# A change to a kernel

A Trainium2 kernel in raw Bass. Each change is traced through the code before it is run; then its result is given, and at the end why.

## The inputs

From the reference program:

~~~python
D_MODEL = 1024
BATCH = 1
SEQ = 2048
DEPTH = 1
N_META = 16
RWKV_WIDTH = D_MODEL // 2
HEAD_DIM = 64
RWKV_HEADS = RWKV_WIDTH // HEAD_DIM
W_LORA = 64
A_LORA = 64
G_LORA = 128
RWKV_PROJ = 3 * RWKV_WIDTH + W_LORA + A_LORA + G_LORA
RWKV_SPLITS = [RWKV_WIDTH, 2 * RWKV_WIDTH, 3 * RWKV_WIDTH, 3 * RWKV_WIDTH + W_LORA, 3 * RWKV_WIDTH + W_LORA + A_LORA]
GN_EPS = 64e-5
S5_WIDTH = D_MODEL // 2
S5_GROUP = 16
S5_GROUPS = S5_WIDTH // S5_GROUP
S5_STATE = 64
N_BRANCH = 2
PROJ_WIDTH = RWKV_PROJ + S5_WIDTH + N_BRANCH * D_MODEL
D_FF = 2816
CONV_W = 3
RMS_EPS = 1e-6
kernel_name = "rwkv7_s5_gated_hybrid_block"
~~~

The reference program's inputs, by name, type and shape:

~~~text
x: float32 [1, 2048, 1024]
meta_tokens: float32 [16, 1024]
norm_mix_pre: float32 [1, 1024]
norm_mix_post: float32 [1, 1024]
w_in: float32 [1, 1024, 4352]
rwkv_shift_mu: float32 [1, 1792]
rwkv_w0: float32 [1, 512]
rwkv_w_up: float32 [1, 64, 512]
rwkv_a0: float32 [1, 512]
rwkv_a_up: float32 [1, 64, 512]
rwkv_g_up: float32 [1, 128, 512]
rwkv_k_k: float32 [1, 512]
rwkv_k_a: float32 [1, 512]
rwkv_r_k: float32 [1, 8, 64]
rwkv_ln_gain: float32 [1, 512]
rwkv_ln_bias: float32 [1, 512]
rwkv_w_branch: float32 [1, 512, 1024]
s5_lambda_re: float32 [1, 32, 64]
s5_lambda_im: float32 [1, 32, 64]
s5_log_dt: float32 [1, 32]
s5_b_re: float32 [1, 32, 64, 16]
s5_b_im: float32 [1, 32, 64, 16]
s5_c_re: float32 [1, 32, 16, 64]
s5_c_im: float32 [1, 32, 16, 64]
s5_d: float32 [1, 512]
s5_w_glu: float32 [1, 512, 2048]
w_out: float32 [1, 1024, 1024]
norm_ffn_pre: float32 [1, 1024]
norm_ffn_post: float32 [1, 1024]
ffn_w_up: float32 [1, 1024, 5632]
ffn_conv_w: float32 [1, 3, 2816]
ffn_conv_b: float32 [1, 2816]
ffn_w_down: float32 [1, 2816, 1024]
~~~

## The kernel

This version passes the check below. Parts that the changes do not touch are left out, as marked.

~~~python
import math
from contextlib import ExitStack
import concourse.bass as bass
from concourse import mybir
F32 = mybir.dt.float32
F32R = mybir.dt.float32r
BF16 = mybir.dt.bfloat16
ALU = mybir.AluOpType
ACT = mybir.ActivationFunctionType
P = 128
D_MODEL, SEQ, N_META = 1024, 2048, 16
T = N_META + SEQ
# ... lines 13 to 31 left out
D_FF, CONV_W = 2816, 3
M_FF = D_FF // P
UP_COLS = 512
UP_ROW = 516
K4 = RWKV_WIDTH // P
N_BLOCKS = 6
N_TOK = T // N_BLOCKS
# ... lines 39 to 58 left out
def norm_in_projection(nc, name, sems, psum, src, gain_rows, x_hi, x_lo, weight, consts, w_tiles, mu, s5_small, s5_bc, s5_tab, s5_u, s5_y, rwkv_out, gate_out, ident, pre,
# ... lines 60 to 91 left out
    G, H, C, N = S5_GROUPS, S5_GROUP, S5_CHUNK, S5_CHUNKS
# ... lines 93 to 97 left out
    with ExitStack() as ctx:
# ... lines 99 to 144 left out
        small, pw_re, pw_im, pw_t, phase, turn_1, turn_2 = carve((16, G), (J, G), (J, G), (2, C // 2, G), (4, G), (G, C), (G, C))
        dt, rate, theta, turns, angle, quarter, mag, sine, cosine, den, coef_re, coef_im, t0, t1, t2, t3 = (small[:, j, :] for j in range(16))
# ... lines 147 to 239 left out
        def _(sp):
# ... lines 241 to 245 left out
            def store_s5(m, v):
                sp.wait_ge(evacuated, m * NB + 2 * NB if m >= SLOTS else NB + FIRST_PRODUCTS - 1 + m)
                groups = P // S5_GROUP
                for a in range(S5_CHUNK):
                    dst = s5_u[a * S5_GROUP:(a + 1) * S5_GROUP, m * groups:(m + 1) * groups, :].rearrange("h g c -> g h c")
# ... lines 251 to 302 left out
            def store_y(t, w, done):
                sp.wait_ge(y_ready, 2 * t + 1 + w + TWO)
                for a in range(C):
                    dst = s5_y[:, bass.ds(2 * H * t + H * w, H), a, :].rearrange("n h c -> h n c")
# ... lines 307 to 796 left out
        def _(dve):
# ... lines 798 to 831 left out
            own = Count(setup_own)
# ... lines 833 to 1051 left out
            def low_square(s, t, span, q, j, n, first):
                dve.wait_ge(square_hi, s + 1)
                V.tensor_tensor(lows[q][:, A_AT, 0:n], fields[q][:, A_AT, 0:n], part_hi[:, 0:n].bitcast(F32), ALU.subtract).then_inc(square_lo, 1)
            def low_rk(s, t, span, q, j, n, first):
                dve.wait_ge(rk_hi, s + 1)
                V.tensor_tensor(lows[q][:, RK_AT, 0:n], fields[q][:, RK_AT, 0:n], part_hi[:, 0:n].bitcast(F32), ALU.subtract).then_inc(rk_lo, 1)
# ... lines 1058 to 1126 left out
    def store_last_y(sp, done):
        for a in range(C):
            dst = s5_y[:, (G - 1) * H:G * H, a, :].rearrange("n h c -> h n c")
            sp.dma_start(dst, y_t[a * H:(a + 1) * H, 1, :].rearrange("h (n c) -> h n c", n=N_BLOCKS)).then_inc(done, 16)
    return store_last_y
def rwkv_chunks(nc, name, sems, psum, prep, v_dram, chunk_decay, masks_dram, bonus_dram, gate_dram, cols, y_hi, y_lo, last_roles_stored, store_last_y, last_y_stored, ident, next_loads, next_split):
    NC_, S = CHUNKS, CHUNK
# ... lines 1134 to 1145 left out
    with ExitStack() as ctx:
# ... lines 1147 to 1526 left out
        def _(dve):
# ... lines 1528 to 1532 left out
            def masks_of(n, lane):
# ... lines 1534 to 1536 left out
                for dst, gram, q_, mk in ((l_t[:, lane], 0, 0, STRICT), (grams[:, lane, GRAM_R], 0, 1, UPTO),
                                          (grams[:, lane, GRAM_A], 1, 0, STRICT), (grams[:, lane, GRAM_KR], 1, 1, UPTO)):
                    V.tensor_tensor(pairs_of(dst), gram_part(lane, gram, q_), pairs_of(wide(mk)), ALU.mult).then_inc(masked[lane], 1)
# ... lines 1540 to 1572 left out
            def norm_mean(c):
# ... lines 1574 to 1578 left out
                V.tensor_tensor(y[:], y[:], wide_stat(0), ALU.subtract).then_inc(norm_own, 1)
# ... lines 1580 to 1588 left out
            def low_part(g, lane, y_g, first, n):
                dve.wait_ge(hi_ready, g + lane + 1)
                V.tensor_tensor(y_lo[:, :, first:first + n], y_g, y_hi[:, :, first:first + n].bitcast(F32), ALU.subtract).then_inc(lo_ready, 1)
# ... lines 1592 to 1597 left out
            def step(g, mains, pres):
# ... lines 1599 to 1602 left out
                if not pres:
                    raw, hi, lo, _, hi_made, lo_made = next_split
                    for n_, part in enumerate((slice(0, 1), slice(1, 3))):
                        dve.wait_ge(hi_made, n_ + 1)
                        V.tensor_tensor(lo[:, part], raw[:, part], hi[:, part].bitcast(F32), ALU.subtract).then_inc(lo_made, 1)
# ... lines 1608 to 1656 left out
        def _(act):
# ... lines 1658 to 1715 left out
            def step(g, parity, mains, pres):
# ... lines 1717 to 1721 left out
                if not pres:
                    raw, hi, _, loaded, hi_made, _ = next_split
                    act.wait_ge(loaded, 16)
                    for part in (slice(0, 1), slice(1, 3)):
                        A.activation(hi[:, part], raw[:, part], ACT.Copy).then_inc(hi_made, 1)
# ... lines 1727 to 1789 left out
        def _(pool):
            G = nc.gpsimd
# ... lines 1792 to 1807 left out
            def gained(g, parity):
# ... lines 1809 to 1816 left out
                G.tensor_tensor(y_lo[:, :, at_cols], y_g, y_hi[:, :, at_cols].bitcast(F32), ALU.subtract).then_inc(lo_ready, 1)
# ... lines 1818 to 1833 left out
def branch_mix(nc, block, name, sems, psum, buffers, ya_hi, ya_lo, a_first, yb_dram, w_tiles, gates, mix_out, weight, gate, raw_own, weight_loaded, gate_a_loaded,
# ... lines 1835 to 1843 left out
    with ExitStack() as ctx:
        y_hi, y_lo, w_hi, w_lo, sig, mixed = buffers
        raw = (raw_own[:], mixed[:, 1, 0:K4 * N_TOK].rearrange("p (k t) -> p k t", k=K4))
# ... lines 1847 to 1871 left out
        def _(sp):
            for u in range(SLOTS):
                sp.sem_inc(stored[u], 16)
            def load_activations(n):
                if n >= 2:
                    sp.wait_ge(act_split_lo, (n - 1) * K4)
                sp.dma_start(raw[n % 2], yb_dram[n].rearrange("(k p) a c -> p k (a c)", p=P)).then_inc(act_loaded[n % 2], 16)
# ... lines 1879 to 1959 left out
        def _(act):
# ... lines 1961 to 1968 left out
            def split_activations(n):
                act.wait_ge(act_loaded[n % 2], 16 * (n // 2) + 16)
                for k in range(K4):
                    nc.scalar.activation(by_place(y_hi, k, n), place_first(raw[n % 2][:, k, :]), ACT.Copy).then_inc(act_split_hi, 1)
# ... lines 1973 to 1994 left out
        def _(dve):
# ... lines 1996 to 1999 left out
            def split(m, u):
                if isinstance(m, int) and m >= KD:
                    return
                for (j, lo), (_, hi), (_, raw_part) in zip(pieces(w_lo[:, u]), pieces(w_hi[:, u]), pieces(weight)):
                    dve.wait_ge(split_hi, PIECES * m + j + 1)
                    nc.vector.tensor_tensor(lo, raw_part, hi.bitcast(F32), ALU.subtract).then_inc(split_lo, 1)
            def split_activations(n):
                for k in range(K4):
                    dve.wait_ge(act_split_hi, n * K4 + k + 1)
                    nc.vector.tensor_tensor(by_place(y_lo, k, n), place_first(raw[n % 2][:, k, :]), by_place(y_hi, k, n).bitcast(F32), ALU.subtract).then_inc(act_split_lo, 1)
            def tile(m, i, u):
# ... lines 2011 to 2019 left out
                for n in range(NB):
# ... lines 2021 to 2033 left out
                    if isinstance(m, int) and m == KD - 1:
                        for k in NEXT_SPLITS.get(n, ()):
                            dve.wait_ge(next_w_hi_done, k + 1)
                            nc.vector.tensor_tensor(next_w_lo[:, k, :], next_w_raw[:, k, :], next_w_hi[:, k, :].bitcast(F32), ALU.subtract).then_inc(next_w_lo_done, 1)
                        if n == NEXT_ACTS_AT:
                            dve.wait_ge(next_acts_hi, 1)
                            nc.vector.tensor_tensor(next_a_lo[:, 0], next_a_raw, next_a_hi[:, 0].bitcast(F32), ALU.subtract).then_inc(next_acts_lo, 1)
# ... lines 2041 to 2044 left out
def token_projection(nc, name, sems, psum, acts, first_col, w_dram, k_tiles, passes, gain, residual, out, out_first, meta_tile, next_norm=None, early=None, begun=None):
# ... lines 2046 to 2059 left out
    row_squares_done, row_std_ready, row_rstd_ready, row_normed, turned, turned_out, next_stored, next_loaded, first_summed = sems(name + "_next", [
        "row_squares_done", "row_std_ready", "row_rstd_ready", "row_normed", "turned", "turned_out", ("next_stored", 2), "next_loaded", "first_summed"])
    with ExitStack() as ctx:
# ... lines 2063 to 2079 left out
        if next_norm:
            next_x, next_first, next_gain, ident, next_loads = next_norm
# ... lines 2082 to 2088 left out
        def raw_of(part, k):
            if part:
                spare = [rows[:, u, :] for u in range(SLOTS)] + [gains[:]]
                return ring(k % NEXT_RAW) if k % NEXT_RAW < RAW else spare[k % NEXT_RAW - RAW]
            spare = [sums[:, j, :] for j in range(k_tiles - RAW)]
            return ring(k) if k < RAW else spare[k - RAW]
# ... lines 2095 to 2120 left out
        def _(sp):
# ... lines 2122 to 2131 left out
            def store(r, u, n, token):
                sp.wait_ge(finished, r + (1 + SLOTS))
                total = flat(sums[:, bass.ds(r, 1), :]) if passes > 1 else sums[0:n, u, :]
                sp.dma_start(out[bass.ds(token + out_first, n), :], total).then_inc(stored[u], 16)
            def load_weights(part, first, last):
                for k in range(first, last):
# ... lines 2138 to 2141 left out
                    sp.dma_start(raw_of(part, k), w_dram[part * k_tiles + k]).then_inc(weight_loaded[part * k_tiles + k], 16)
# ... lines 2143 to 2166 left out
            def load_first(r):
                sp.wait_ge(next_stored[r % SLOTS], 16 * (r // SLOTS) + 32)
                at = CONV_W - 1 + r * P % UP_COLS
                for quarter, k in ((0, 0), (2, K4)) if r < UP_COLS // P else ((1, 0), (3, K4)):
                    sp.dma_start(next_first[quarter][:, :, at:at + P], next_x[r, :, k:k + K4]).then_inc(next_loaded, 16)
# ... lines 2172 to 2200 left out
            if next_norm:
                store_next(TILES - 1, 1)
                sp.wait_ge(next_loaded, 16 * 4 * (UP_COLS // P))
# ... lines 2204 to 2236 left out
        def _(act):
# ... lines 2238 to 2240 left out
            for part in range(passes):
# ... lines 2242 to 2250 left out
                def finish(s, r, u, i, n, token, part=part):
# ... lines 2252 to 2256 left out
                    if passes > 1:
                        act.wait_ge(summed, r + 1)
                        total = flat(sums[:, bass.ds(r, 1), :])
                    else:
                        act.wait_ge(k_done, (s + 2) * k_tiles)
                        total = banks
                    act.wait_ge(scaled, r + 1)
                    act.wait_ge(squares_done, r + 1)
                    nc.scalar.activation(squares[0:n, :], total, ACT.Square, accum_out=stat[0:n, u, 0:1]).then_inc(squares_done, 1)
# ... lines 2266 to 2276 left out
                for k in range(0 if begun else k_tiles):
# ... lines 2278 to 2284 left out
                    nc.scalar.activation(w_hi[:, k, :], raw_of(part, k), ACT.Copy).then_inc(w_hi_done, 1)
# ... lines 2286 to 2294 left out
        def _(dve):
# ... lines 2296 to 2306 left out
            for part in range(passes):
                def split(s, r, u, i, n, token):
                    dve.wait_ge(acts_hi, s + 1)
                    nc.vector.tensor_tensor(a_lo[:, u, :, 0:n], (a_raw if n == P else a_meta)[:, :, 0:n], a_hi[:, u, :, 0:n].bitcast(F32), ALU.subtract).then_inc(acts_lo, 1)
                def finish(s, r, u, i, n, token):
# ... lines 2312 to 2314 left out
                    if passes > 1:
                        total = source = flat(sums[:, bass.ds(r, 1), :])
                        dve.wait_ge(k_done, (s + 2) * k_tiles)
                        nc.vector.tensor_tensor(total, total, banks, ALU.add).then_inc(summed, 1)
                        dve.wait_ge(summed, r + 1)
                        dve.sem_inc(evacuated, 1)
                    else:
                        total, source = sums[0:n, u, :], banks
# ... lines 2323 to 2326 left out
                    nc.vector.scalar_tensor_tensor(total, source, stat[0:n, u, 2:3], gains[0:n, :], ALU.mult, ALU.mult).then_inc(scaled, 1)
# ... lines 2328 to 2331 left out
                    nc.vector.tensor_tensor(total, total, rows[0:n, u, :], ALU.add).then_inc(finished, 1)
                    if next_norm:
# ... lines 2334 to 2338 left out
                        nc.vector.tensor_scalar(row_normed_buf[0:n, u, :], total, row_stat[0:n, u, 2:3], None, ALU.mult).then_inc(row_normed, 1)
                        if not isinstance(r, int) or r > 0:
                            channels_out(r - 1, 1 - u, i + u - 1, P)
                def first_sums():
                    a11, a21, a12, a22, s1, s2 = next_first
                    own = slice(CONV_W - 1, CONV_W - 1 + UP_COLS)
                    dve.wait_ge(next_loaded, 16 * 4 * (UP_COLS // P))
# ... lines 2346 to 2351 stand in the diff
                    gain_of = next_gain.rearrange("p (b k) -> p b k", b=2)
                    if n < P:
                        for b, quarter in ((0, 0), (1, 2)):
                            nc.vector.tensor_tensor(next_first[quarter][:, :, 0:CONV_W - 1], banks[:, b, :, n - CONV_W + 1:n],
                                                    gain_of[:, b].unsqueeze(2).broadcast_to([P, 4, CONV_W - 1]), ALU.mult).then_inc(turned_out, 1)
                        return
                    dve.wait_ge(next_stored[u], 16 * i + 16)
# ... lines 2359 to 2361 left out
                    split(part * TILES, 0, 0, 0, P, 0)
                for k in range(0 if begun else k_tiles):
                    q = part * k_tiles + k
                    dve.wait_ge(w_hi_done, q + 1)
                    nc.vector.tensor_tensor(w_lo[:, k, :], raw_of(part, k), w_hi[:, k, :].bitcast(F32), ALU.subtract).then_inc(w_lo_done, 1)
                if part == passes - 1:
                    dve.wait_ge(gain_loaded, 16)
# ... lines 2369 to 2374 stand in the diff
        c11_done, c12_done, c21_done, c22_done, edge_done, tap_done, conv_done, gelu_done, b_used, stored, late_stored = sems(name, [
            ("m1_loaded", 2), ("b12_loaded", 2), ("b22_loaded", 2), "t_ready", "w_hi_ready", "w_lo_ready", ("product_done", 7), "p1_copied", "u2_copied", "u3_copied",
            "c11_done", "c12_done", "c21_done", "c22_done", "edge_done", "tap_done", ("conv_done", 2), ("gelu_done", 2), ("b_used", 2), ("stored", 2), "late_stored"])
    second_loaded, s_ready, x_hi_ready, x_lo_ready, piece_loaded, piece_summed, piece_stored, row_loaded, rows_summed, rows_stored = sems(name + "_x", [
        ("second_loaded", 7), ("s_ready", 7), ("x_hi_ready", 7), ("x_lo_ready", 7), "piece_loaded", "piece_summed", "piece_stored", "row_loaded", "rows_summed",
        ("rows_stored", 2)])
    with ExitStack() as ctx:
# ... lines 2382 to 2385 left out
        EDGE = CONV_W - 1
        a_pre = sb("a_pre", [P, 2, EDGE + 2 * UP_COLS])
        b_pre = sb("b_pre", [P, 2, 2 * UP_COLS])
        hidden = sb("hidden", [P, 2, 2 * UP_COLS])
        edge = sb("edge", [P, M_FF, EDGE])
        FF_PAIRS, LAST = M_FF // 2, M_FF // 2 - 1
        FIRST, SECOND = range(2)
        REST = 16 * (UP_COLS // P)
        END = EDGE + UP_COLS
        A11, A21, A12, A22 = range(4)
        O_A11, O_A12, O_S2, O_S3, O_A22, O_S1, O_S4 = range(7)
# ... lines 2397 to 2403 stand in the diff
        PIECES = K4 * 2
# ... lines 2405 to 2414 stand in the diff
        def units(phase):
            return ((0, 0, 0, END // 2 + 1), (1, 0, END // 2 + 1, END), (2, 1, EDGE, END)) if phase == FIRST else ((0, 0, EDGE, END), (1, 1, EDGE, END))
        n_units = lambda phase: len(units(phase))
        units_before = lambda phase, m: 3 * m if phase == FIRST else 3 * FF_PAIRS + 2 * m
        ALL_UNITS = units_before(SECOND, FF_PAIRS)
        pair_of = lambda phase, m: m if phase == FIRST else FF_PAIRS + m
        of_part = lambda phase, part: [w for w in units(phase) if w[1] == part]
# ... lines 2422 to 2426 left out
        def first_half(part, half, c0, c1):
            return a_pre[:, half, c0:c1] if part == 0 else b_pre[:, half, c0 - EDGE:c1 - EDGE]
        def second_half(part, half, c0, c1):
            return a_pre[:, half, UP_COLS + c0:UP_COLS + c1] if part == 0 else b_pre[:, half, UP_COLS + c0 - EDGE:UP_COLS + c1 - EDGE]
        T_COUNT = {P_6: (3, 4), P_7: (5, 6), P_4: (7, 8), P_5: (1, 2)}
        def phases(eng, body):
            body(FIRST, 0, True, False, None)
            with eng.Fori(0, K4) as k:
                for h in range(2):
                    body(FIRST, 2 * k + 1 + h, False, False, (k, h))
            body(FIRST, LAST - 1, False, False, None)
            body(FIRST, LAST, False, True, None)
            body(SECOND, 0, True, False, None)
            with eng.Fori(1, LAST) as m:
                body(SECOND, m, False, False, None)
            body(SECOND, LAST, False, True, None)
        @block.sync
# ... lines 2444 to 2450 stand in the diff
                    for t in range(UP_COLS // P):
                        sp.dma_start(dst[:, :, t * P:(t + 1) * P], x_rest[r0 + t, :, k:k + K4]).then_inc(second_loaded[step], 16)
                else:
                    for h in range(2):
                        sp.wait_ge(piece_stored, 16 * 4 * PIECES)
                        sp.dma_start(dst[:, :, h * PIECE:(h + 1) * PIECE],
                                     x_sums[SUMS.index(step)].rearrange("(k h) p t -> h p k t", h=2)[h]).then_inc(second_loaded[step], 16)
            def load_piece(m, k, h):
                sp.wait_ge(piece_stored, 16 * 4 * m - 16 * 4 + 16)
                for quarter in (A11, A21, A12, A22):
                    r0 = (2 if quarter in (A11, A12) else 3) * UP_COLS // P + 2 * h
                    kq = k if quarter in (A11, A21) else k + K4
                    sp.dma_start(piece[:, quarter].rearrange("p (t c) -> p t c", c=P),
                                 x_rest[r0:r0 + 2, :, bass.ds(kq, 1)].rearrange("t p o c -> p t (o c)")).then_inc(piece_loaded, 16)
            def store_piece(m, k, h):
                sp.wait_ge(piece_summed, 4 * m)
                for n, quarter in enumerate((A11, A21, A22, A12)):
                    sp.dma_start(x_sums[n, bass.ds(2 * k + h, 1)].rearrange("o p t -> p (o t)"), piece[:, quarter]).then_inc(piece_stored, 16)
# ... lines 2469 to 2474 left out
            def store(phase, m, half, done, count):
                sp.wait_ge(b_used[half], count + 2)
                n = 2 * UP_COLS // P
                sp.dma_start(hidden_out[phase * n:(phase + 1) * n, :, half, bass.ds(m + 1, 1), :].rearrange("t p o c -> p t (o c)"),
                             hidden[:, half].rearrange("p (t c) -> p t c", c=P)).then_inc(done, 16)
            def load_row(m):
# ... lines 2481 to 2483 left out
                sp.dma_start(held_a.rearrange("p (t c) -> p t c", c=P),
                             hidden_out[0:2 * UP_COLS // P, :, 0, bass.ds(m + 1, 1), :].rearrange("t p o c -> p t (o c)")).then_inc(row_loaded, 16)
            def store_rows(m, done):
                sp.wait_ge(rows_summed, 2 * m + 2)
                for n, total in enumerate((held_b, held_a)):
                    sp.dma_start(hidden_sums[n, :, :, bass.ds(m, 1), :].rearrange("t p o c -> p t (o c)"), total.rearrange("p (t c) -> p t c", c=P)).then_inc(done[n], 16)
# ... lines 2490 to 2493 left out
            def pair(phase, m, first, last, extra):
# ... lines 2495 to 2514 left out
                if final:
                    sp.wait_ge(stored[1], 16 * FF_PAIRS + 16)
                    sp.wait_ge(product_done[P_2], ALL_UNITS)
                    for q in range(SLOTS):
                        sp.dma_start(down.raw(q, 0), down.act_source(q, 0)).then_inc(down.raw_loaded[q], 16)
                    for k in range(down.W_OWN):
                        sp.dma_start(down.weight_raw(0, k), down.weight_source(0, k)).then_inc(down.w_raw_loaded[k], 16)
                    sp.wait_ge(product_done[P_6], ALL_UNITS)
# ... lines 2523 to 2540 left out
            for q, k in ((2, down.K_PAIRS - 3), (3, down.K_PAIRS - 1)):
                sp.wait_ge(down.w_lo_done, k + 1)
                sp.dma_start(down.raw(q, 0), down.act_source(q, 0)).then_inc(down.raw_loaded[q], 16)
            sp.wait_ge(product_done[P_3], ALL_UNITS)
# ... lines 2545 to 2552 left out
        def _(pe):
            pe.sem_inc(c21_done, 3)
            pe.sem_inc(c12_done, 3)
            def pair(phase, m, first, last, extra):
                g, u0, n = pair_of(phase, m), units_before(phase, m), n_units(phase)
                for step in range(7):
                    for v, part, c0, c1 in units(phase):
# ... lines 2560 to 2565 left out
                        cols = slice(c0 - first_column(phase), c1 - first_column(phase))
# ... lines 2567 to 2574 left out
                        pe.wait_ge(x_lo_ready[step], phase + 1)
                        for k in range(K4):
                            mm = nc.tensor.matmul(out, w_hi[:, q % 7, k, :], x_lo(phase, step)[:, k, cols], start=False, stop=closes and k == K4 - 1, skip_group_check=True)
                        mm.then_inc(product_done[step], 1)
            phases(pe, pair)
        @block.scalar
        def _(act):
# ... lines 2582 to 2586 left out
                else:
                    act.wait_ge(t_ready, 8 * g + T_COUNT[step][part])
                nc.scalar.activation(w_hi[:, q % 7], weight_of(part, step), ACT.Copy).then_inc(w_hi_ready, 1)
            def x_high(phase, op):
                if phase == SECOND:
                    act.wait_ge(second_loaded[op], (REST if op in QUARTER else 32))
                    act.wait_ge(product_done[op], units_before(SECOND, 0))
# ... lines 2594 to 2600 stand in the diff
            def copies(phase, m, step, part, into, free, copied):
                for v, _, c0, c1 in of_part(phase, part):
                    act.wait_ge(product_done[step], units_before(phase, m) + v + 1)
                    act.wait_ge(*free)
                    late = into is second_half
                    s0 = max(c0, EDGE) if late else c0
                    half = {P_1: 0, P_6: 1, P_7: 1, P_4: 0}[step]
                    nc.scalar.activation(into(part, half, s0, c1), psum[:, a_bank(v), s0 - c0:c1 - c0], ACT.Copy).then_inc(copied, 1)
            def last_tap(phase, m, half):
                g, u_a = pair_of(phase, m), units_before(phase, m) + of_part(phase, 0)[-1][0] + 1
# ... lines 2611 to 2617 left out
                if phase == SECOND and (not isinstance(m, int) or m > 0):
                    act.wait_ge(rows_summed, 2 * m - 1)
                nc.scalar.activation(hidden[:, half], a_pre[:, half, EDGE:EDGE + 2 * UP_COLS], ACT.Identity, scale=conv_w[:, bass.ds(2 * m + half + 2 * M_FF, 1)],
# ... lines 2621 to 2624 left out
            def down_high(q):
                act.wait_ge(down.raw_loaded[q], 16)
                act.wait_ge(product_done[P_6 if q == 0 else P_7], ALL_UNITS)
                nc.scalar.activation(down.a_hi[:, q], down.raw(q, 0), ACT.Copy).then_inc(down.acts_hi, 1)
            def down_weight_high(k):
                step, units_left = ((P_1, 0), (P_1, 0), (P_7, 0), (P_4, 0), (P_4, 0), (P_4, 0), (P_4, 0), (P_5, 0), (P_5, 0), (P_3, 1), (P_3, 0))[k]
                act.wait_ge(*((down.w_raw_loaded[k], 16) if k < down.W_OWN else (down.first_loaded[k - down.W_OWN], 16)))
                act.wait_ge(w_lo_ready, 14 * 2 * FF_PAIRS)
                act.wait_ge(product_done[step], ALL_UNITS - units_left)
                nc.scalar.activation(down.w_hi(0, k), down.weight_raw(0, k), ACT.Copy).then_inc(down.w_hi_done, 1)
            DOWN_FIRST = {9: ((0,), ()), 10: ((), (0, 1)), 11: ((), (2, 3, 4, 5)), 12: ((1,), (6, 7, 8))}
            x_high(FIRST, O_A11)
# ... lines 2637 to 2644 left out
            def pair(phase, m, first, last, extra):
                g, u0 = pair_of(phase, m), units_before(phase, m)
                final = last and phase == SECOND
                for q in range(14):
# ... lines 2649 to 2651 left out
                    if step == P_1:
                        starts = first and phase == FIRST
                        for of in ((0, 1) if q == 0 else ()) if starts else (part,):
                            copies(phase, m, step, of, first_half, conv_free(0) if of == 0 else b_free(0), p1_copied)
                    if step == P_6:
                        copies(phase, m, step, part, first_half, conv_free(1) if part == 0 else b_free(1), u2_copied)
                    if step == P_7:
# ... lines 2659 to 2663 left out
                    if not (final and q >= 7):
                        act.wait_ge(product_done[step], u0 + of_part(phase, part)[-1][0] + 1)
                        high(g if q < 7 else g + 1, (q + 7) % 14)
                    if q == 1 and not (first and phase == FIRST):
# ... lines 2668 to 2675 left out
                    if final and q == 13:
                        down_weight_high(9)
                        down_weight_high(10)
                    if q == 13:
                        last_tap(phase, m, 1)
                    if first and phase == FIRST:
                        for at, op in ((3, O_S3), (4, O_A22), (6, O_S1), (8, O_S4)):
# ... lines 2683 to 2689 stand in the diff
                        for at, op in ((2, O_S1), (4, O_S4)):
                            if q == at:
                                x_high(SECOND, op)
            phases(act, pair)
            gelu(2 * FF_PAIRS - 1, 1)
        @block.vector
        def _(dve):
# ... lines 2697 to 2700 left out
            def weight_sum(g, which):
                started = isinstance(g, int) and g == 0
                for part in range(2):
# ... lines 2704 to 2711 left out
                    elif which == 2:
                        dve.wait_ge(b22_loaded[part], 16 * g)
                    if which > 1:
                        dve.wait_ge(t_ready, 8 * g + (part + 1 if which == 2 else 4))
                    out, one, other = ((t1, b12, b11), (t2, b22, t1), (b12, b22, b12), (t4, b21, t2))[which - 1]
                    V.tensor_tensor(out, one, other, ALU.subtract).then_inc(t_ready, 1)
            def low(g, q):
# ... lines 2719 to 2738 stand in the diff
                p11, p21, p12, p22 = (piece[:, quarter] for quarter in (A11, A21, A12, A22))
                V.tensor_tensor(p22, p21, p22, ALU.add).then_inc(piece_summed, 1)
                V.tensor_tensor(p21, p11, p21, ALU.subtract).then_inc(piece_summed, 1)
                dve.wait_ge(piece_summed, 4 * m - 2)
                V.tensor_tensor(p11, p22, p11, ALU.subtract).then_inc(piece_summed, 1)
                dve.wait_ge(piece_summed, 4 * m - 1)
                V.tensor_tensor(p12, p12, p11, ALU.subtract).then_inc(piece_summed, 1)
            def added(phase, m, step, part, into, half, copied, done):
                for v, _, c0, c1 in of_part(phase, part):
                    u = units_before(phase, m) + v
                    s0 = max(c0, EDGE) if into is second_half else c0
                    dve.wait_ge(product_done[step], u + 1)
                    dve.wait_ge(copied, u + 1)
                    dst = into(part, half, s0, c1)
                    V.tensor_tensor(dst, psum[:, c_bank(v), s0 - c0:c1 - c0], dst, ALU.add).then_inc(done, 1)
            def conv(phase, m, half):
                g, u0 = pair_of(phase, m), units_before(phase, m)
                u_a = u0 + of_part(phase, 0)[-1][0] + 1
                if phase == SECOND:
                    V.tensor_copy(a_pre[:, half, 0:EDGE], edge[:, bass.ds(2 * m + half, 1)].rearrange("p o e -> p (o e)")).then_inc(edge_done, 1)
                dve.wait_ge(tap_done, 4 * g + 2 * half + 1)
                if phase == FIRST:
                    V.tensor_copy(edge[:, bass.ds(2 * m + half, 1)].rearrange("p o e -> p (o e)"), a_pre[:, half, 2 * UP_COLS:2 * UP_COLS + EDGE]).then_inc(edge_done, 1)
                dve.wait_ge(edge_done, 2 * g + half + 1)
                out = hidden[:, half]
                tap = lambda j: a_pre[:, half, j:j + 2 * UP_COLS]
# ... lines 2765 to 2777 left out
            def down_low(q):
                dve.wait_ge(down.acts_hi, q + 1)
                dve.wait_ge(product_done[P_7], ALL_UNITS)
                V.tensor_tensor(down.a_lo[:, q], down.raw(q, 0), down.a_hi[:, q].bitcast(F32), ALU.subtract).then_inc(down.acts_lo, 1)
            def down_weight_low(k):
                dve.wait_ge(down.w_hi_done, k + 1)
                V.tensor_tensor(down.w_lo(0, k), down.weight_raw(0, k), down.w_hi(0, k).bitcast(F32), ALU.subtract).then_inc(down.w_lo_done, 1)
            DOWN_FIRST = {10: ((0,), ()), 11: ((), (0, 1, 2)), 12: ((1,), (3, 4, 5, 6, 7, 8))}
            def sum_rows(m, g):
                dve.wait_ge(b_used[0], g + 2)
                dve.wait_ge(b_used[1], g + 2)
                dve.wait_ge(rows_stored[0], 16 * m + 16)
                V.tensor_tensor(held_b, hidden[:, 0], hidden[:, 1], ALU.add).then_inc(rows_summed, 1)
                dve.wait_ge(row_loaded, 16 * m + 16)
# ... lines 2792 to 2797 stand in the diff
            low(0, 1)
            low(0, 2)
            weight_sum(0, 1)
# ... lines 2801 to 2814 stand in the diff
                for q in range(14):
                    step, part = q // 2, q % 2
                    if step == P_2:
                        added(phase, m, step, part, first_half, 0, p1_copied, c11_done)
                    if step == P_5:
                        added(phase, m, step, part, second_half, 1, u3_copied, c22_done)
                    if step == P_3:
# ... lines 2822 to 2826 left out
                    if q == 3 and not (first and phase == FIRST):
                        gated(g - 1, 1, u0)
                        if phase == SECOND and not first:
# ... lines 2830 to 2867 left out
class DownOperands:
    RAW, W_OWN, W_RAW, RING, LEAD = 4, 4, 12, 18, 5
    K_PAIRS, STEPS, TILES = M_FF // 2, 7, SEQ // P // 2
    LAST = STEPS * TILES - 1
    HALF = D_MODEL // 2
    P_2, P_5, P_3, P_1, P_6, P_7, P_4 = range(STEPS)
    A11, A12, A21, A22, S1, S2 = range(6)
# ... lines 2875 to 2883 left out
            self.held_raw, self.held_w_raw = sb("raw", [P, self.RAW, self.K_PAIRS, P]), sb("w_raw", [P, self.W_OWN, self.HALF])
# ... lines 2885 to 2903 left out
    def raw(self, q, n):
        return self.held_raw[:, self.raw_slot[q, n]]
    def act_source(self, q, n):
        which, t = self.ACTS_OF[q // self.TILES][n], q % self.TILES
        if which in (self.S1, self.S2):
# ... lines 2909 to 2918 left out
        which = self.WEIGHTS_OF[s][n]
        if which in (self.T1, self.T2):
# ... lines 2921 to 2927 left out
def ffn_down(nc, block, name, sems, psum, down, up_banks_free, up_rows_summed, up_late_stored, gain, residual, out):
    HALF, K_PAIRS, STEPS, TILES, LAST, RING = down.HALF, down.K_PAIRS, down.STEPS, down.TILES, down.LAST, down.RING
    P_2, P_5, P_3, P_1, P_6, P_7, P_4 = range(STEPS)
# ... lines 2931 to 2936 left out
    act_loads, raw_slot, raw_count, act_sum_count, raw = down.act_loads, down.raw_slot, down.raw_count, down.act_sum_count, down.raw
# ... lines 2938 to 2956 left out
    def _(sp):
        def load_act(q, n):
            j = act_loads.index((q, n))
            sp.wait_ge(acts_lo, act_loads[j - down.RAW][0] + 1)
            sp.dma_start(raw(q, n), down.act_source(q, n)).then_inc(raw_loaded[raw_slot[q, n]], 16)
# ... lines 2962 to 3037 left out
    def _(act):
        def high(q):
# ... lines 3040 to 3044 left out
            nc.scalar.activation(a_hi[:, q % SLOTS], raw(q, 0), ACT.Copy).then_inc(acts_hi, 1)
# ... lines 3046 to 3103 left out
    def _(dve):
        V = nc.vector
        def low(q):
            dve.wait_ge(acts_hi, q + 1)
            V.tensor_tensor(a_lo[:, q % SLOTS], raw(q, 0), a_hi[:, q % SLOTS].bitcast(F32), ALU.subtract).then_inc(acts_lo, 1)
        def act_sum(q):
# ... lines 3110 to 3113 left out
            V.tensor_tensor(raw(q, 0), raw(q, 0), raw(q, 1), ALU.subtract).then_inc(act_summed, 1)
        def weight_sum(s, k):
# ... lines 3116 to 3119 left out
            V.tensor_tensor(weight_raw(s, k, 0), weight_raw(s, k, 0), weight_raw(s, k, 1), ALU.subtract).then_inc(w_summed, 1)
        def weight_low(s, k):
            dve.wait_ge(w_hi_done, number_of[s, k] + 1)
            V.tensor_tensor(w_lo(s, k), weight_raw(s, k), w_hi(s, k).bitcast(F32), ALU.subtract).then_inc(w_lo_done, 1)
# ... lines 3124 to 3132 left out
        def finish_first_half(r):
            total = sums[:, r, :]
            inverted(r)
            V.scalar_tensor_tensor(total, total, stat[:, r, 4:5], gains, ALU.mult, ALU.mult).then_inc(scaled, 1)
            dve.wait_ge(scaled, r + 1)
            dve.wait_ge(rows_loaded[r % 2], 16 * (r // 2) + 16)
            V.tensor_tensor(total, total, rows[r % 2], ALU.add).then_inc(finished, 1)
# ... lines 3140 to 3144 left out
        def finish_second_half(q):
# ... lines 3146 to 3151 left out
            for cols in ((slice(0, D_MODEL),) if q < LAST else (slice(HALF, D_MODEL), slice(0, HALF))):
                total = sums[:, r, cols]
                V.scalar_tensor_tensor(total, total, stat[:, r, 4:5], rows[r % 2][:, cols], ALU.mult, ALU.add).then_inc(finished, 1)
# ... lines 3155 to 3183 left out
def hybrid_block(nc, ins, out):
# ... lines 3185 to 3200 left out
    with ExitStack() as ctx:
# ... lines 3202 to 3217 left out
        def normed_part(name, stack):
            return stack.enter_context(nc.sbuf_tensor(name, [P, KD, T], F32R))
        last_roles_stored, last_y_stored = sems("prep_chunk", ["last_roles_stored", "last_y_stored"])
        with ExitStack() as both:
            pre = both.enter_context(nc.sbuf_tensor("proj_pre", [P, 2 + T], F32))
            with ExitStack() as inner:
                x_hi, x_lo = normed_part("x_hi", inner), normed_part("x_lo", inner)
                w_first = inner.enter_context(nc.sbuf_tensor("proj_weight", [P, KD, P], F32))
                store_last_y = norm_in_projection(
                    nc, "proj", sems, psum, ins["h0"], ins["mix_pre"], x_hi, x_lo, w_first, ((cols, ins["columns"]), (ident, ins["identity"])),
# ... lines 3228 to 3230 left out
        with ExitStack() as inner:
# ... lines 3232 to 3236 left out
            with ExitStack() as ahead:
                ahead.enter_context(nc.sbuf_tensor("chunk_space", [P, CHUNK_SPACE], F32))
# ... lines 3239 to 3248 left out
        with ExitStack() as both:
# ... lines 3250 to 3253 left out
            with ExitStack() as inner:
                up_weight = inner.enter_context(nc.sbuf_tensor("up_weight", [P, 2, 2, KD, P], F32))
                first_set_loaded, = sems("mixout_up", ["first_set_loaded"])
                with ExitStack() as first:
                    x_first = [first.enter_context(nc.sbuf_tensor(f"up_x_first{n}", [P, K4, UP_ROW], F32))[:] for n in range(6)]
# ... lines 3259 to 3286 left out
                SLOTS_FIRST = (12, 10, 13, 9, 11, 5)
                SLOT_ORDER = SLOTS_FIRST + tuple(n for n in range(14) if n not in SLOTS_FIRST)
                x_raw = dict(zip(SLOTS_FIRST, x_first))
                with ExitStack() as raw:
                    for n in SLOTS_FIRST:
                        raw.enter_context(nc.sbuf_tensor(f"up_x_held{n}", [P, K4, UP_ROW], F32))
                    for n in SLOT_ORDER[6:]:
                        x_raw[n] = raw.enter_context(nc.sbuf_tensor(f"up_x_raw{n}", [P, K4, UP_ROW], F32))[:]
                x_space = {n: inner.enter_context(nc.sbuf_tensor(f"up_x{n}", [P, K4, UP_ROW], F32R))[:] for n in SLOT_ORDER}
                down.take_semaphores("up_down", sems)
                with nc.Block() as block:
                    up_done = ffn_up(nc, block, "up", sems, psum, x_space, x_raw, up_weight, ins["w_up_sets"], h_normed, up_sums,
# ... lines 3299 to 3358 left out
~~~

## The check

Each version is built for the chip and then run in the instruction-level simulator with its race detector on. The run must end, and the outputs must be finite and agree with the reference within bounds. A version can fail by a data race, a semaphore race, a deadlock, NaN or inf, wrong values, a read of memory that it has not written, or a refusal by the build. The simulator fills memory that was never written with NaN and refuses most reads of bytes that still belong to an earlier tile.

## Change 1, to the kernel above

~~~diff
--- before.py
+++ after.py
@@ -2346,6 +2346,11 @@
                     nc.vector.tensor_tensor(s1[:, :, 0:own.stop], a21[:, :, 0:own.stop], a22[:, :, 0:own.stop], ALU.add).then_inc(first_summed, 1)
                     dve.wait_ge(first_summed, 1)
                     nc.vector.tensor_tensor(s2[:, :, own], s1[:, :, own], a11[:, :, own], ALU.subtract).then_inc(first_summed, 1)
+                def last_sum():
+                    a11, a21, a12, a22, s1, s2 = next_first
+                    own = slice(CONV_W - 1, CONV_W - 1 + UP_COLS)
+                    dve.wait_ge(first_summed, 2)
+                    nc.vector.tensor_tensor(a21[:, :, own], a11[:, :, own], a21[:, :, own], ALU.subtract).then_inc(first_summed, 1)
                 def channels_out(r, u, i, n):
                     dve.wait_ge(turned, r + 1 + SLOTS)
                     banks = psum[:, 4 + 2 * u:6 + 2 * u, :].rearrange("p b (k t) -> p b k t", t=P)
@@ -2369,6 +2374,7 @@
                 tiles(dve, split, finish if part == passes - 1 else None, part, 1 if next_norm else 0)
                 if next_norm:
                     channels_out(TILES, 0, TILES // 2, N_META)
+                    last_sum()
 def ffn_up(nc, block, name, sems, psum, x_space, x_raw, w_raw, w_sets, x_rest, x_sums, conv_w, conv_b, hidden_out, ahead):
     first_set_loaded, held_a, held_b, hidden_sums, down = ahead
     m1_loaded, b12_loaded, b22_loaded, t_ready, w_hi_ready, w_lo_ready, product_done, p1_copied, u2_copied, u3_copied, \
@@ -2397,7 +2403,8 @@
         P_1, P_2, P_6, P_7, P_4, P_5, P_3 = range(7)
         FIRST_RAW = (12, 10, 13, 9)
         HI_AT = (0, 2, 4, 6, 8, 10, 13)
-        LO_AT = (1, 3, 5, 7, 9, 11, 12)
+        LO_AT = ((1, 3, 7, 5, 9, 11, 12), (1, 3, 5, 7, 9, 11, 12))
+        SUM_AT = {O_S2: 5, O_S3: 10, O_S1: 11, O_S4: 12}
         QUARTER = {O_A11: A11, O_A12: A12, O_A22: A22}
         SUMS = (O_S2, O_S3, O_S1, O_S4)
         PIECE = UP_COLS // 2
@@ -2405,10 +2412,10 @@
         def rows_of(phase, slot):
             return slot if phase == FIRST else slot.rearrange("p k t -> p (k t)")[:, 0:K4 * UP_COLS].rearrange("p (k t) -> p k t", k=K4)
         x_hi = lambda phase, op: rows_of(phase, x_space[HI_AT[op]])
-        x_lo = lambda phase, op: rows_of(phase, x_space[LO_AT[op]])
+        x_lo = lambda phase, op: rows_of(phase, x_space[LO_AT[phase][op]])
         raw_of = lambda quarter: x_raw[FIRST_RAW[quarter]]
-        sum_of = lambda op: x_raw[LO_AT[op]]
-        source_of = lambda phase, op: raw_of(QUARTER[op]) if phase == FIRST and op in QUARTER else rows_of(phase, x_raw[LO_AT[op]])
+        sum_of = lambda op: x_raw[SUM_AT[op]]
+        source_of = lambda phase, op: rows_of(SECOND, x_raw[LO_AT[SECOND][op]]) if phase == SECOND else raw_of(QUARTER[op]) if op in QUARTER else sum_of(op)
         used = lambda phase: slice(0, END if phase == FIRST else UP_COLS)
         first_column = lambda phase: 0 if phase == FIRST else EDGE
         piece = held_a.rearrange("p (q t) -> p q t", q=4)
@@ -2444,7 +2451,11 @@
         def _(sp):
             def load_second(step):
                 sp.wait_ge(product_done[step], units_before(SECOND, 0))
-                dst = rows_of(SECOND, x_raw[LO_AT[step]])
+                if step == P_6:
+                    sp.wait_ge(product_done[P_7], units_before(SECOND, 0))
+                if step == P_7:
+                    sp.wait_ge(product_done[P_6], units_before(SECOND, 0))
+                dst = rows_of(SECOND, x_raw[LO_AT[SECOND][step]])
                 if step in QUARTER:
                     r0 = (2 if QUARTER[step] in (A11, A12) else 3) * UP_COLS // P
                     k = 0 if QUARTER[step] == A11 else K4
@@ -2594,7 +2605,7 @@
                 elif op not in QUARTER:
                     act.wait_ge(s_ready[op], 1)
                     if op == O_S1:
-                        act.wait_ge(s_ready[O_S3], 1)
+                        act.wait_ge(x_lo_ready[O_S3], 1)
                     if op == O_S4:
                         act.wait_ge(x_lo_ready[O_A12], 1)
                 nc.scalar.activation(x_hi(phase, op)[:, :, used(phase)], source_of(phase, op)[:, :, used(phase)], ACT.Copy).then_inc(x_hi_ready[op], 1)
@@ -2683,7 +2694,7 @@
                             if q == at:
                                 x_high(FIRST, op)
                     if last and phase == FIRST:
-                        for at, op in ((4, O_A11), (6, O_A12), (8, O_S2), (11, O_S3), (13, O_A22)):
+                        for at, op in ((4, O_A11), (6, O_A12), (10, O_S2), (11, O_S3), (13, O_A22)):
                             if q == at:
                                 x_high(SECOND, op)
                     if first and phase == SECOND:
@@ -2719,20 +2730,16 @@
                 step, part = q // 2, q % 2
                 dve.wait_ge(w_hi_ready, 14 * g + q + 1)
                 V.tensor_tensor(w_lo[:, q % 7], weight_of(part, step), w_hi[:, q % 7].bitcast(F32), ALU.subtract).then_inc(w_lo_ready, 1)
-            def x_sum(op):
-                raw = lambda quarter: raw_of(quarter)[:, :, 0:END]
-                total = lambda op: sum_of(op)[:, :, 0:END]
-                if op == O_S3:
-                    V.tensor_tensor(total(O_S3), raw(A11), raw(A21), ALU.subtract).then_inc(s_ready[O_S3], 1)
-                else:
-                    dve.wait_ge(s_ready[O_S2], 1)
-                    dve.wait_ge(s_ready[O_S3], 1)
-                    dve.wait_ge(x_lo_ready[O_A11], 1)
-                    V.tensor_tensor(total(O_S4), raw(A12), total(O_S2), ALU.subtract).then_inc(s_ready[O_S4], 1)
+            def last_x_sum():
+                dve.wait_ge(s_ready[O_S2], 1)
+                dve.wait_ge(s_ready[O_S3], 1)
+                dve.wait_ge(x_lo_ready[O_A11], 1)
+                V.tensor_tensor(sum_of(O_S4)[:, :, 0:END], raw_of(A12)[:, :, 0:END], sum_of(O_S2)[:, :, 0:END], ALU.subtract).then_inc(s_ready[O_S4], 1)
             def x_low(phase, op):
                 dve.wait_ge(x_hi_ready[op], phase + 1)
-                if phase == FIRST and op == O_S2:
+                if phase == FIRST and op == O_S3:
                     dve.wait_ge(s_ready[O_S4], 1)
+                    dve.wait_ge(x_lo_ready[O_S2], 1)
                 V.tensor_tensor(x_lo(phase, op)[:, :, used(phase)], source_of(phase, op)[:, :, used(phase)], x_hi(phase, op)[:, :, used(phase)].bitcast(F32), ALU.subtract).then_inc(x_lo_ready[op], 1)
             def sum_piece(m):
                 dve.wait_ge(piece_loaded, 16 * 4 * m)
@@ -2792,6 +2799,7 @@
                 dve.wait_ge(rows_summed, 2 * m + 1)
                 V.tensor_tensor(held_a, held_b, held_a, ALU.subtract).then_inc(rows_summed, 1)
             V.tensor_tensor(sum_of(O_S2)[:, :, 0:EDGE], sum_of(O_S1)[:, :, 0:EDGE], raw_of(A11)[:, :, 0:EDGE], ALU.subtract).then_inc(s_ready[O_S2], 1)
+            V.tensor_tensor(sum_of(O_S3)[:, :, 0:EDGE], raw_of(A11)[:, :, 0:EDGE], raw_of(A21)[:, :, 0:EDGE], ALU.subtract).then_inc(s_ready[O_S3], 1)
             dve.sem_inc(s_ready[O_S1], 1)
             low(0, 0)
             x_low(FIRST, O_A11)
@@ -2801,14 +2809,13 @@
             x_low(FIRST, O_A12)
             low(0, 3)
             weight_sum(0, 2)
-            x_sum(O_S3)
-            x_sum(O_S4)
             low(0, 4)
             x_low(FIRST, O_S2)
             low(0, 5)
             weight_sum(0, 3)
             weight_sum(0, 4)
             low(0, 6)
+            last_x_sum()
             def pair(phase, m, first, last, extra):
                 g, u0 = pair_of(phase, m), units_before(phase, m)
                 final = last and phase == SECOND
~~~

### Trace

1. Hunks in order.
- `last_sum()` is defined: DVE writes `a21[:, :, own] = a11 - a21` after `first_summed >= 2`.
- It is called after `channels_out(TILES, ...)`.
- `LO_AT` becomes one tuple per phase; `SUM_AT` is new, with S2:5, S3:10, S1:11, S4:12.
- `x_lo`, `sum_of` and `source_of` follow these.
- `load_second` waits for both P_6 and P_7 at those two steps.
- `x_high` of S1 waits `x_lo_ready[O_S3]` in place of `s_ready[O_S3]`.
- `x_high(SECOND, O_S2)` moves from q 8 to q 10.
- `x_sum` becomes `last_x_sum` (S4 only); `x_low(FIRST, O_S3)` takes the waits.
- A two-column S3 edge is added, and the two `x_sum` calls go. `last_x_sum` stands after `low(0, 6)`.

2. Slot map. `SLOTS_FIRST = (12, 10, 13, 9, 11, 5)` against `a11, a21, a12, a22, s1, s2` gives A11=12, A21=10, A12=13, A22=9, S1=11, S2=5, matching `FIRST_RAW`. `x_raw` and `x_space` are allocated in the same `SLOT_ORDER` with equal sizes, so slot n of one lies over slot n of the other. HI slots for ops 0 to 6 are 0, 2, 4, 6, 8, 10, 13. New FIRST LO slots are 1, 3, 7, 5, 9, 11, 12; SECOND keeps 1, 3, 5, 7, 9, 11, 12. The S3 sum therefore replaces A21 in slot 10, x_lo S2 goes to 7, and x_lo S3 goes to 5 over the S2 sum.

3. `last_sum`. Is a21 still needed by `first_sums`? s1 reads it and gives the first increment; s2 gives the second. The wait for 2 covers both, and the later increment makes 3, beyond either printed wait. The loads are 8 tiles times 2 DMAs times 16 = 256, equal to `16 * 4 * (UP_COLS // P)`, which `first_sums` awaits in full. The Trainium skill warns that DVE issue order does not make a same-engine read after write safe; here the semaphore is used. The call site of `first_sums` is in left-out lines. If it precedes the end of `tiles`, as its last-tile loads suggest, the wait is met. The output is exactly in1's range, fp32 in SBUF, so the operand is legal and no element is displaced.

4. Columns 0:2 of S3. `last_sum` covers 2:514 only. Columns 0:2 of A11 are written by `channels_out` on the meta tile, quarters 0 and 2. Columns 0:2 of A21 have a left-out writer, but the unchanged s1 line already reads `a21[:, :, 0:own.stop]`, so that read is not new. The added up-block line computes `A11 - A21` for 0:EDGE in slot 10. Every column 0:514 thus becomes A11 - A21, the same sign as the removed `raw(A11) - raw(A21)`. `s_ready[O_S3]` reaches 1 there, while the wide part was finished in the preceding stage, like the wide part of S2 in slot 5.

5. Slot 12, the A11 raw, overwritten by S4. Its readers are the S2 edge, the S3 edge, `x_high(A11)` and `x_low(A11)`. `last_x_sum` waits `s_ready[O_S2]`, `s_ready[O_S3]` and `x_lo_ready[O_A11]`; the last of these waited for the high part. All readers are closed. Its inputs, slot 13 (A12) and slot 5 (S2), must still be intact. x_lo A12 writes slot 3 and x_lo S2 now writes slot 7, so neither is destroyed by running `x_low(FIRST, O_S2)` first. The `s_ready[O_S4]` wait was rightly taken off S2.

6. Slot 5, S2 sum overwritten by x_lo S3. Readers are `x_high(S2)` on ACT, `x_low(S2)` and `last_x_sum`. The new condition waits `s_ready[O_S4]` and `x_lo_ready[O_S2]`; the latter implies the ACT read through `x_hi_ready`. Both producers stand before `pair` on the DVE, so this does not wait for a later DVE instruction.

7. Slot 10, S3 sum overwritten by x_hi S1. Readers are `x_high(S3)` and `x_low(S3)`; the new wait on `x_lo_ready[O_S3]` covers both. Could it deadlock? ACT runs this at q 6, after `act.wait_ge(product_done[step], ...)` with step 3. PE's step 3 itself needs `x_lo_ready[3] >= 1`. The condition already holds there, so no cycle is added. x_hi S4 over slot 13 still waits S4's sum and `x_lo_ready[O_A12]`, leaving no A12 reader.

8. Preamble order. Does moving `last_x_sum` behind `low(0, 6)` starve someone? `s_ready[O_S4]` is needed by `x_high(S4)` at q 8 and by `x_low(S3)`; `x_high(S3)` at q 3 needs only `s_ready[O_S3]`. `low(0, 6)` waits `w_hi_ready >= 7`. The seven highs belong to ACT's preamble, whose lines 2637 to 2644 are left out, but S4's high is printed inside the pair. No printed dependency runs from those highs to S4.

9. Phase change. SECOND S2 goes to slot 5, where FIRST x_lo S3 was read by P_7; SECOND S3 goes to 7, where FIRST x_lo S2 was read by P_6. `units_before(SECOND, 0)` is 3 * 11 = 33. P_6's load now waits `product_done[P_6]` and `product_done[P_7]` for 33, and P_7's load the same pair. All FIRST matmuls on both slots are finished before either DMA writes. The FIRST DVE and ACT users of slot 5 precede those matmuls through `s_ready`, `x_lo_ready` and PE's wait. SECOND `source_of` and `x_lo` both use `LO_AT[SECOND]`, so the split is in place as before. `load_second` and SECOND's sources name the same slots.

10. Liveness at the seam. With 33 needed from P_7 in the last FIRST pair, a load at the old q 8 would come just behind that product. ACT at q 10 has already waited for P_4 and for P_5's part 0, so P_7's 33 is certain by then. S3 follows at q 11. On ACT, `t_ready` for next-pair P_6 is needed only by highs at q 11 and 12, after the S2 high.
Two orders are left out: where SP calls `load_second(P_6)` among other loads, and at which q the DVE runs `x_low(SECOND, O_S2)`. A DVE position ahead of work that ACT needs by q 10, or an SP load needed by P_7 queued behind the call, could stall. The printed lines show neither, so no failure is found here.

11. First and last uses in PE. `x_lo(phase, step)[:, k, cols]` takes the phase, so FIRST step 2 reads slot 7 (written by `x_low` over 0:514) and step 3 reads slot 5. FIRST units span columns 0:514, all written. Slot 7 needs no sum now: its first write in this stage is x_lo S2, before any read. No buffer grows.

12. Weighing. Slots 5, 7, 10 and 12 are all reused with every reader awaited, and the arithmetic is unchanged. The riskiest new access is the SECOND DMA into slot 5 while FIRST P_7 may still read it; `sp.wait_ge(product_done[P_7], units_before(SECOND, 0))` closes it. A stall at the seam through left-out SP or DVE order remains the main doubt. The forecast is a pass.

Verdict before the run: it passes the check (chance of passing: 81 in 100).

### Result

The version passed the check. It also gave the right result on a Trainium2 chip.

## Why change 1 passed

A near version failed with a data race:

~~~text
RaceCondition: Single-core race (core 0)
WRITE(down_sums) without proper synchronization with prior op READ(up_x5) which is PE instruction #17720, but this WRITE is only synchronized with PE instructions through #17698. The current op is SDMA packets on HWDGE queue of SP (qSPDynamicHW) engines 0,1,2,3,4,5,6,7,8,9,10,11,12,13,14,15 (#1504 on engine 0).
Prior Instruction I-15087 :  PE Matmult out=[dt.float32@psum_set+512:[[4096, 128], [1, 512]]] in=[dt.float32r@up_x5_set+512:[[2064, 128], [1, 512]], dt.float32r@up_w_hi_set+128:[[3584, 128], [1, 128]]] start_tensor_calc=False stop_tensor_calc=False tile_size=(128, 128) tile_position=(0, 0) 
[cut]
~~~

From that version to this one (the hunks that bear on the fault; one other is left out):

~~~diff
--- before.py
+++ after.py
@@ -2404,5 +2404,5 @@
         FIRST_RAW = (12, 10, 13, 9)
         HI_AT = (0, 2, 4, 6, 8, 10, 13)
-        LO_AT = (1, 3, 7, 5, 9, 11, 12)
+        LO_AT = ((1, 3, 7, 5, 9, 11, 12), (1, 3, 5, 7, 9, 11, 12))
         SUM_AT = {O_S2: 5, O_S3: 10, O_S1: 11, O_S4: 12}
         QUARTER = {O_A11: A11, O_A12: A12, O_A22: A22}
@@ -2413,8 +2413,8 @@
             return slot if phase == FIRST else slot.rearrange("p k t -> p (k t)")[:, 0:K4 * UP_COLS].rearrange("p (k t) -> p k t", k=K4)
         x_hi = lambda phase, op: rows_of(phase, x_space[HI_AT[op]])
-        x_lo = lambda phase, op: rows_of(phase, x_space[LO_AT[op]])
+        x_lo = lambda phase, op: rows_of(phase, x_space[LO_AT[phase][op]])
         raw_of = lambda quarter: x_raw[FIRST_RAW[quarter]]
         sum_of = lambda op: x_raw[SUM_AT[op]]
-        source_of = lambda phase, op: rows_of(SECOND, x_raw[LO_AT[op]]) if phase == SECOND else raw_of(QUARTER[op]) if op in QUARTER else sum_of(op)
+        source_of = lambda phase, op: rows_of(SECOND, x_raw[LO_AT[SECOND][op]]) if phase == SECOND else raw_of(QUARTER[op]) if op in QUARTER else sum_of(op)
         used = lambda phase: slice(0, END if phase == FIRST else UP_COLS)
         first_column = lambda phase: 0 if phase == FIRST else EDGE
@@ -2452,5 +2452,9 @@
             def load_second(step):
                 sp.wait_ge(product_done[step], units_before(SECOND, 0))
-                dst = rows_of(SECOND, x_raw[LO_AT[step]])
+                if step == P_6:
+                    sp.wait_ge(product_done[P_7], units_before(SECOND, 0))
+                if step == P_7:
+                    sp.wait_ge(product_done[P_6], units_before(SECOND, 0))
+                dst = rows_of(SECOND, x_raw[LO_AT[SECOND][step]])
                 if step in QUARTER:
                     r0 = (2 if QUARTER[step] in (A11, A12) else 3) * UP_COLS // P
~~~

The easiest place to break was outside the printed edits: which step still reads slot 5 when the last pair ends. In the final pair SP waits `sp.wait_ge(product_done[P_6], ALL_UNITS)` and then runs left-out lines. The passing kernel kept SECOND x_lo of S2, the P_6 operand, in slot 5, so that wait freed the slot.

The near version used `LO_AT = (1, 3, 7, 5, 9, 11, 12)` in both phases. That gave slot 5 to S3, read by P_7, which PE issues after P_6. The message shows it: the PE read is `up_x5` at offset 512 with 512 columns, the k=1 block of SECOND's packed rows. The weight offset is 128 in rows of 3584, that is q % 7 = 0 and k=1, so q=7: P_7, part 1. The SP write `down_sums` is synchronized only through #17698, 22 instructions earlier, likely the end of P_6. The exact write is in left-out lines, so that part is likely.

`LO_AT[SECOND]` restores 5 for P_6. The slots now swap owners between phases, and the crossed `product_done` waits in `load_second` protect FIRST's last readers from the DMA. The rule, that a DMA write into a slot must wait for PE's last read of it, comes from the code and the message.

The trace in hindsight. The forecast was right. Step 9 did most: it found that SECOND keeps slot 5 for S2 and that both loads wait for 33 on P_6 and P_7. It did not ask what the down stage writes into slot 5 after `product_done[P_6]`, the reason SECOND keeps the old map, so the near version's race was not foreseen. Step 10's doubt, a stall through left-out SP or DVE order, is settled by the run: none occurs. Steps 3 (call site of `first_sums`), 4 (writer of A21's edge), 8 (ACT preamble) and 10 rested on left-out lines.

To carry over. When a change moves an operand to another slot, list every later stage that reuses that slot and check that its wait covers the step that now reads it last, not only the step that read it before. If the map then differs by phase, check also the waits where one phase hands over to the next.
